# A change to a kernel

A Trainium2 kernel in raw Bass. Each change is traced through the code before it is run; then its result is given, and at the end why.

## The inputs

From the reference program:

~~~python
D_MODEL = 1024
BATCH = 1
SEQ = 256
DEPTH = 2
PLE_DIM = 256
EPS = 1e-6
CHUNK = 64
ROPE_THETA = 10000.0
RET_HEADS = 4
RET_DK = 128
RET_DV = 256
RET_QK = RET_HEADS * RET_DK
RET_V = RET_HEADS * RET_DV
GDN_HEADS = 8
GDN_DK = 128
GDN_DV = 128
GDN_QK = GDN_HEADS * GDN_DK
GDN_V = GDN_HEADS * GDN_DV
GDN_CONV_DIM = 2 * GDN_QK + GDN_V
CONV_WIDTH = 4
D_FF = 2816
N_EXPERTS = 8
TOP_K = 2
D_FF_EXPERT = 1408
N_DENSE = (DEPTH + 1) // 2
N_MOE = DEPTH // 2
OFF_RQ = RET_QK
OFF_RK = OFF_RQ + RET_QK
OFF_RV = OFF_RK + RET_V
OFF_RG = OFF_RV + RET_V
OFF_GQKV = OFF_RG + GDN_CONV_DIM
OFF_GZ = OFF_GQKV + GDN_V
OFF_GA = OFF_GZ + GDN_HEADS
OFF_GB = OFF_GA + GDN_HEADS
OFF_MG_RET = OFF_GB + D_MODEL
D_IN = OFF_MG_RET + D_MODEL
SPLIT_IDX = (OFF_RQ, OFF_RK, OFF_RV, OFF_RG, OFF_GQKV, OFF_GZ, OFF_GA, OFF_GB, OFF_MG_RET)
N_MIXERS = 2
N_A_LAYERS = (DEPTH + 1) // 2
N_B_LAYERS = DEPTH // 2
HG_EXPAND = 128
HG_HEADS = D_MODEL // HG_EXPAND
HG_KDIM = HG_EXPAND
HG_CHUNK = 32
def setup_inputs(seed=0):
    out = dict(first_inputs(seed))
    for name, value in second_inputs(seed + 1).items():
        if name != "x":
            out[name + "_2"] = value
    return out
def setup_inputs(seed=0):
    import zlib
    import numpy as np
    out = dict(_drawn_inputs(seed))
    spreads = {}
    factors = {'norm_ple': 8.0}
    for name, (base, spread) in spreads.items():
        noise = np.random.default_rng([zlib.crc32(name.encode()), seed]).standard_normal(out[name].shape)
        drawn = base * np.exp(spread * noise) if base else spread * noise
        out[name] = jnp.asarray(drawn.astype(out[name].dtype))
    for name, factor in factors.items():
        out[name] = (out[name] * factor).astype(out[name].dtype)
    return out
~~~

## The kernel

This version passes the check below. Parts that the changes do not touch are left out, as marked.

~~~python
from contextlib import ExitStack
import numpy as np
import concourse.bass as bass
from concourse import mybir
F32 = mybir.dt.float32
U32 = mybir.dt.uint32
I32 = mybir.dt.int32
ALU = mybir.AluOpType
ACT = mybir.ActivationFunctionType
AX = mybir.AxisListType.X
P = 128
T = 256
# ... lines 13 to 18 left out
GH = 8
HALF = 4
# ... lines 21 to 27 left out
HG_C = 32
# ... lines 29 to 32 left out
def shape_constants():
# ... lines 34 to 55 left out
    c["hg"] = ((i[:, None] <= i[None, :]) & (i[:, None] // HG_C == i[None, :] // HG_C)).astype(f)
# ... lines 57 to 77 left out
def host_layout(x):
# ... lines 79 to 84 left out
    for l in range(DEPTH):
# ... lines 86 to 91 left out
        b[f"alog{l}"] = np.broadcast_to(x["a_log"][l][None, :], (P, GH))
        b[f"dtb{l}"] = np.broadcast_to(x["dt_bias"][l][None, :], (P, GH))
# ... lines 94 to 101 left out
def build(nc, columns, ins, out, unit_freed):
    ctx = ExitStack()
    with ctx:
# ... lines 105 to 137 left out
        hsum, hms, hrs = small_tile(16), small_tile(16), small_tile(16)
# ... lines 139 to 151 left out
        psum_full = sem("psum_full")
        act_step, dve_step, pool_step = sem("act_step"), sem("dve_step"), sem("pool_step")
# ... lines 154 to 157 left out
        nat_ready, t_by_dve, t_by_act = sem("nat_ready"), sem("t_by_dve"), sem("t_by_act")
# ... lines 159 to 167 left out
        hn_sq, hn_ms, hn_rs = sem("hn_sq"), sem("hn_ms"), sem("hn_rs")
# ... lines 169 to 177 left out
        hg_q, hg_f, hg_lb, hg_ff, hg_ln, hg_b, hg_exp, hg_mul, hg_nat, hg_a, hg_s, hg_lo = (
            sem(n) for n in ("hg_q", "hg_f", "hg_lb", "hg_ff", "hg_ln", "hg_b", "hg_exp", "hg_mul", "hg_nat", "hg_a", "hg_s", "hg_lo"))
        at_v, at_s, at_p, at_t, at_o, at_lse, at_lo, at_part = (
            sem(n) for n in ("at_v", "at_s", "at_p", "at_t", "at_o", "at_lse", "at_lo", "at_part"))
        y_zero, gate_row, ple_out, plg_out, hg_v, hg_gt, tab_sin = (
            sem(n) for n in ("y_zero", "gate_row", "ple_out", "plg_out", "hg_v", "hg_gt", "tab_sin"))
# ... lines 184 to 209 left out
        def slab_list():
# ... lines 211 to 249 left out
            for l in range(DEPTH):
                if l % 2 == 0:
# ... lines 252 to 256 left out
                    halves("ho", ins["hgrn_w_out_2"][0])
# ... lines 258 to 350 left out
        def full(eng, name):
            eng.wait_ge(*full_at[name])
            return ps[slot_of[name]]
        def free(name):
            freed_now[name] = (name_of[id(last[0][0])], last[0][1])
# ... lines 356 to 359 left out
        def dstep(dve, i_):
            steps["dve"] += 1
            i_.then_inc(tick(dve_step), 1)
            dve.wait_ge(dve_step, steps["dve"])
# ... lines 364 to 377 left out
        def linear_t(pe, slab, unit, src=uT, first=None, early=False, between=None, ready=None):
            acc = take_unit(pe, unit)
            for half in range(2):
                if ready is not None:
                    ready(half)
# ... lines 383 to 392 left out
        def linear_t_tile(pe, acc, w, half, m, src, first=None):
# ... lines 394 to 697 left out
        def turn_pe(pe, name, src):
            pe.wait_ge(nat_ready, T_ORDER.index(name) + 1)
# ... lines 700 to 713 left out
        def halves_pe(pe, name, src, lo_ready, lo_n, slab, unit, dst, early=False):
# ... lines 715 to 729 left out
            pe.wait_ge(nat_ready, turned(name))
# ... lines 731 to 826 left out
        def rope_pool(pool, n, dst, cos, ready=None):
            pool.wait_ge(*((rope_in, n + 1) if ready is None else ready))
            pool.tensor_tensor(dst.rearrange("p (a t) -> p a t", a=4), rope_x[n % 2].rearrange("p (a t) -> p a t", a=4),
                               cos.unsqueeze(1).broadcast_to([P, 4, T]), ALU.mult).then_inc(tick(rope_cos), 1)
        def rope_dve(dve, n, dst, sin, half, scale=None, ready=None):
            dve.wait_ge(*((rope_in, n + 1) if ready is None else ready))
            if n:
                dve.wait_ge(rope_out, n)
            for a in (0, half):
                b = half - a
                i_ = dve.tensor_tensor(rope_tmp[a:a + half].rearrange("p (a t) -> p a t", a=4),
                                       rope_x[n % 2][b:b + half].rearrange("p (a t) -> p a t", a=4),
                                       sin[b:b + half].unsqueeze(1).broadcast_to([half, 4, T]), ALU.mult)
# ... lines 840 to 842 left out
            if scale is not None:
                dstep(dve, i_)
                d4 = dst.rearrange("p (a t) -> p a t", a=4)
                i_ = dve.tensor_tensor(d4, d4, scale.unsqueeze(1).broadcast_to([P, 4, T]), ALU.mult)
# ... lines 847 to 923 left out
        def mixer_tail_pe(pe, l):
# ... lines 925 to 949 left out
            for t in range(TT):
                acc = take_unit(pe, f"v{l}{t}")
                for n in range(GH):
# ... lines 953 to 957 left out
            pe.matmul(acc[:, 0:GH], triu, g0, start=True, stop=True)
            pe.matmul(acc[:, GH:2 * GH], ones, g0, start=True, stop=False)
            mm = pe.matmul(acc[:, GH:2 * GH], triu, g1, start=False, stop=True)
# ... lines 961 to 967 left out
            for j in range(2):
                linear_t(pe, f"wo{l}", f"wo{l}{j}", merged, early=bool(j),
                         ready=lambda half: pe.wait_ge(merged_out, 4 * l + 3 + half))
# ... lines 971 to 988 left out
        def solve_pe(pe, l, half):
            def spread(n):
                i = l * GH + n
# ... lines 992 to 998 left out
            def gram(n):
                i = l * GH + n
# ... lines 1001 to 1009 left out
            h0 = half * HALF
            spread(h0)
            for n in range(h0, h0 + HALF):
                if n + 1 < h0 + HALF:
                    spread(n + 1)
                gram(n)
                for i in range(2):
                    beside_pe(pe, l, 24 * half + 2 * (n - h0) + i)
# ... lines 1018 to 1046 left out
            for i in range(HALF):
                mm = pe.matmul(acc[:, i * P:(i + 1) * P], XT[:, i, :], vb[:, 0, (h0 + i) * P:(h0 + i + 1) * P],
# ... lines 1049 to 1052 left out
            for i in range(HALF):
# ... lines 1054 to 1057 left out
            for i in range(HALF):
                mm = pe.matmul(acc[:, i * P:(i + 1) * P], XT[:, HALF + i, :], vb[:, 1, (h0 + i) * P:(h0 + i + 1) * P],
# ... lines 1060 to 1063 left out
            for i in range(HALF):
# ... lines 1065 to 1070 left out
        def mixer_act(act, l):
# ... lines 1072 to 1124 left out
            for half in range(2):
                s = 2 * l + half
                for n in range(half * HALF, half * HALF + HALF):
                    i = l * GH + n
# ... lines 1129 to 1146 left out
            turn_lo_act(act, f"ogdn{l}", oT, col(f"gdn_gn{l}").broadcast_to([P, KT]))
# ... lines 1148 to 1184 left out
        def mixer_dve(dve, l):
# ... lines 1186 to 1208 left out
            def retention(what):
# ... lines 1210 to 1237 left out
                if n == RET_H - 1:
                    dve.nop().then_inc(tick(nat_ready), 1)
# ... lines 1240 to 1298 left out
            dve.tensor_tensor(g2(gx), ga, col(f"dtb{l}").unsqueeze(1).broadcast_to([P, TT, GH]), ALU.add).then_inc(tick(ab_x), 1)
# ... lines 1300 to 1308 left out
            i_ = dve.scalar_tensor_tensor(gbeta[:, :, 0:2].rearrange("p c t -> p t c"), g2(gx), -1.0,
                                     nea.unsqueeze(1).broadcast_to([P, TT, GH]), ALU.mult, ALU.mult)
# ... lines 1311 to 1317 left out
            for t in range(TT):
                unit = f"v{l}{t}"
                acc = full(dve, unit)
                i_ = dve.tensor_tensor(vb[:, t, :].rearrange("p (n c) -> p n c", c=P), acc[:, :].rearrange("p (n c) -> p n c", c=P),
                                       gbeta[:, :, 2 + t].unsqueeze(2).broadcast_to([P, GH, P]), ALU.mult)
# ... lines 1323 to 1331 left out
            turn_hi_dve(dve, f"ogdn{l}", oT, col(f"gdn_gn{l}").broadcast_to([P, KT]))
# ... lines 1333 to 1376 left out
        def solve_dve(dve, l, half):
            s = 2 * l + half
            h0 = half * HALF
            def decay(n):
# ... lines 1381 to 1384 left out
                dve.tensor_scalar(d[:, T:384], acc[:, P:T], gcn[:, GH + n:GH + n + 1], 0.0, ALU.subtract, ALU.min).then_inc(tick(dec_arg), 1)
                dve.tensor_tensor(kb[n % 2], cv[:, 8 + n, :], acc[:, 512:768], ALU.mult).then_inc(tick(kb_out), 1)
                free(unit)
            decay(h0)
            for n in range(h0, h0 + HALF):
                if n + 1 < h0 + HALF:
# ... lines 1391 to 1393 left out
                dve.wait_ge(dec_mask, 2 * (l * GH + n) + 2)
                dve.tensor_tensor(AT[:, n - h0, :], acc[:, 0:384], decS[n % 2], ALU.mult).then_inc(tick(a_out), 1)
                dve.tensor_tensor(QK[:, n - h0, :], acc[:, 512:896], decI[n % 2], ALU.mult).then_inc(tick(a_out), 1)
# ... lines 1397 to 1400 left out
            idb = ident.unsqueeze(1).broadcast_to([P, 8, P])
# ... lines 1402 to 1431 left out
            dve.nop().then_inc(tick(nat_ready if half else gdn_lo), 1)
        def head_norm_dve(dve, n, unit, gated, hsqr):
# ... lines 1434 to 1438 left out
            i_ = dve.tensor_tensor(hsqr.rearrange("p (n c) -> p n c", c=P), acc[:, :].rearrange("p (n c) -> p n c", c=P),
                                   hrs[:, 0:8].unsqueeze(2).broadcast_to([P, 8, P]), ALU.mult)
            dstep(dve, i_)
            free(unit)
            src = hsqr.rearrange("p (t n c) -> p t n c", n=4, c=P) if len(gated.shape) == 4 else hsqr.rearrange("p (n c) -> p n c", c=P)
            dstep(dve, dve.tensor_tensor(gated, gated, src, ALU.mult))
        def head_norm_pool(pool, n):
            pool.wait_ge(hn_ms, n + 1)
            pool.tensor_tensor(hrs[:, 0:8], hms[:, 0:8], mhalf[:, 0:8], ALU.pow).then_inc(tick(hn_rs), 1)
        def heads_pool(pool, n, k0, k1):
            pool.wait_ge(hn_ms, n + 1)
            pool.tensor_tensor(hrs[:, k0:k1], hms[:, k0:k1], mhalf[:, k0:k1], ALU.pow).then_inc(tick(hn_rs), 1)
        def mixer_pool(pool, l):
# ... lines 1452 to 1459 left out
            def spread(n):
                if l * GH + n >= 2:
                    pool.wait_ge(kb_out, l * GH + n - 1)
                pool.tensor_copy(bc[n % 2], gbeta[:, n, :].unsqueeze(2).broadcast_to([P, 4, P])).then_inc(tick(ab_bc), 1)
            spread(0)
            for half in range(2):
                s = 2 * l + half
                h0 = half * HALF
                for n in range(h0, h0 + HALF):
                    i = l * GH + n
                    if n + 1 < h0 + HALF:
# ... lines 1471 to 1476 left out
                pool.wait_ge(a_out, 2 * (l * GH + h0 + HALF))
                for lev in range(7):
# ... lines 1479 to 1482 left out
                    m = col(f"mg{lev}").unsqueeze(1).broadcast_to([P, HALF, P])
                    pool.tensor_tensor(CT[:, 0:HALF, :], AT[:, :, 0:P], m, ALU.mult)
                    pool.tensor_tensor(CT[:, HALF:8, :], AT[:, :, T:384], m, ALU.mult).then_inc(tick(c_out), 1)
                if half == 0:
                    spread(HALF)
# ... lines 1488 to 1619 left out
        def quad_up_dve(dve, name, e, g, before_last=None, after_last=None):
# ... lines 1621 to 1643 left out
            hg = hid_of(name, e, g).rearrange("p a t -> p (a t)")
            if name == "ffn1":
                dstep(dve, dve.tensor_tensor(sil[:, 0:n * T], sil[:, 0:n * T], both_t[:, 0:n * T], ALU.mult))
                i_ = dve.tensor_tensor(hid[g][:, 0:n, :], sil[:, 0:n * T].rearrange("p (a t) -> p a t", t=T),
                                       gateb[:, e:e + 1, :].broadcast_to([P, n, T]), ALU.mult)
            else:
                i_ = dve.tensor_tensor(hg, sil[:, 0:n * T], both_t[:, 0:n * T], ALU.mult)
# ... lines 1651 to 2223 left out
        def moe_dve(dve):
# ... lines 2225 to 2234 left out
            other, own = l2.unsqueeze(2).broadcast_to(full4), l2.unsqueeze(3).broadcast_to(full4)
            dve.tensor_tensor(four(gt4), other, own, ALU.is_gt)
            dstep(dve, dve.tensor_tensor(four(eq4), other, own, ALU.is_equal))
            low = col("low").rearrange("p (r e) -> p r e", e=EXPERTS).unsqueeze(1).broadcast_to(full4)
# ... lines 2239 to 2255 left out
            dstep(dve, dve.tensor_tensor(cmp8, key.unsqueeze(1).broadcast_to(full3), key.unsqueeze(2).broadcast_to(full3), ALU.is_gt))
            dstep(dve, dve.tensor_reduce(rank8, cmp8, AX, ALU.add))
            dstep(dve, dve.tensor_tensor(oh8, rank8.unsqueeze(1).broadcast_to(full3),
                                         col("order", 0, 8).unsqueeze(2).broadcast_to(full3), ALU.is_equal))
            dstep(dve, dve.tensor_tensor(ix8, oh8, col("order", 0, 8).unsqueeze(1).broadcast_to(full3), ALU.mult))
            dstep(dve, dve.tensor_reduce(ixs, ix8, AX, ALU.add))
            dve.tensor_copy(by_rank, ixs).then_inc(tick(rt_idx), 1)
            oh4 = oh8.unsqueeze(1).broadcast_to(full4)
            per_e = lambda x: x.rearrange("p (t e) -> p t e", t=TT).unsqueeze(2).broadcast_to(full4)
# ... lines 2265 to 2330 left out
        def moe_pool(pool):
            stat_pool(pool, "ffn1")
            pool.wait_ge(rt_l, 1)
            pool.tensor_copy(gbc, pg[:, :, 0:N_WIDE].unsqueeze(3).broadcast_to([P, TT, N_WIDE, P])).then_inc(tick(gate_b), 1)
# ... lines 2335 to 2393 left out
        def ple_dve(dve, l):
# ... lines 2395 to 2402 left out
            dve.tensor_tensor(plg[:, 0:4, :], acc[:, :].rearrange("p (k t) -> p k t", t=T),
                              rbs.unsqueeze(1).broadcast_to([P, 4, T]), ALU.mult).then_inc(tick(plg_raw), 1)
# ... lines 2405 to 2519 left out
        def post_dve(dve, name, following):
# ... lines 2521 to 2523 left out
            yg = yg_ffn if name in BLOCKED else yg_mix
            root_dve(dve, name)
            base = 4 * ["spost0", "spostf0", "spost1", "spostf1"].index(name)
            for i, (a, b) in enumerate(PARTS):
                c = slice(a * T, b * T)
                dve.wait_ge(y_out, base + i + 1)
                i_ = dve.tensor_tensor(yg[:, a:b, :], yg[:, a:b, :], rbs.unsqueeze(1).broadcast_to([P, b - a, T]), ALU.mult)
                dstep(dve, i_)
                dve.tensor_tensor(flat8(h)[:, c], flat8(h)[:, c], flat8(yg)[:, c], ALU.add).then_inc(tick(h_new), 1)
            if following is not None:
                n, sqb = SQ_ORDER.index(following), flat8(squares(following))
                dve.wait_ge(sq_done, 4 * n + 1)
                dstep(dve, dve.tensor_tensor(half_sum, sqb[:, 0:2 * T], sqb[:, 2 * T:4 * T], ALU.add))
                dve.tensor_tensor(sq_acc, half_sum[:, 0:T], half_sum[:, T:2 * T], ALU.add).then_inc(tick(sq_sum), 1)
        NC = T // HG_C
        hq = area(0, 2048).rearrange("p (k t) -> p k t", t=T)
        hk = area(2, 2048).rearrange("p (k t) -> p k t", t=T)
        hf = area(4, 2048).rearrange("p (k t) -> p k t", t=T)
        hv = area(6, 2048).rearrange("p (t d) -> p t d", t=TT)
        hg = area(8, 2048).rearrange("p (t d) -> p t d", t=TT)
        ki = area(10, 2048).rearrange("p (k t) -> p k t", t=T)
        ke = area(12, 2048).rearrange("p (k t) -> p k t", t=T)
        hb = area(14, 2048).rearrange("p (k t) -> p k t", t=T)
        kn = area(16, 2048).rearrange("p (t d) -> p t d", t=TT)
        aT = area(18, 2048).rearrange("p (t n c) -> p t n c", t=TT, c=P)
        S = [area(k, 1024).rearrange("p (n c) -> p n c", c=P) for k in (20, 2, 3, 4, 5, 14, 15, 21)]
        s_tmp = area(22, 1024).rearrange("p (n c) -> p n c", c=P)
        hsq2 = [area(23, 1024), area(10, 1024)]
        hcol = {4: 0, 5: 8, 6: 12}
        lasts = small_tile(GH * NC).rearrange("p (n c) -> p n c", c=NC)
        def final_pe(pe):
            pe.wait_ge(gsq_done, 1)
            stat_pe(pe, "final")
            spread_pe(pe, "smix0")
        def hgrn_pe(pe):
            quad_pe(pe, "hq", False, sums_ready=TQ_AT["smix0"], first="smix0", s1=area(22, 2048))
            quad_pe(pe, "hf", False)
            quad_pe(pe, "hv", True)
            quad_pe(pe, "hgt", True)
            pe.wait_ge(hg_mul, 6)
            for t in range(TT):
                acc = take_unit(pe, f"kn{t}")
                for n in range(GH):
                    mm = pe.transpose(acc[:, n * P:(n + 1) * P], ke[:, n, t * P:(t + 1) * P], ident)
                mm.then_inc(tick(psum_full), 1)
            for t in range(TT):
                acc = take_unit(pe, f"ha{t}")
                for n in range(GH):
                    c = slice(t * P, (t + 1) * P)
                    mm = pe.matmul(acc[:, n * P:(n + 1) * P], ki[:, n, c], hq[:, n, c], start=True, stop=True)
                mm.then_inc(tick(psum_full), 1)
            pe.wait_ge(hg_nat, 2)
            pe.wait_ge(hg_v, 1)
            def grow_state(c):
                t, r = c // 4, HG_C * (c % 4)
                acc_u = take_unit(pe, f"hu{c}", 2 + c % 2)
                for n in range(GH):
                    mm = pe.matmul(acc_u[:, n * P:(n + 1) * P], kn[r:r + HG_C, t, n * P:(n + 1) * P],
                                   hv[r:r + HG_C, t, n * P:(n + 1) * P], start=True, stop=True, tile_position=(r, 0))
                mm.then_inc(tick(psum_full), 1)
            def within(t):
                pe.wait_ge(hg_a, t + 1)
                acc = take_unit(pe, f"ho{t}", t)
                for n in range(GH):
                    pe.matmul(acc[:, n * P:(n + 1) * P], aT[:, t, n, :], hv[:, t, n * P:(n + 1) * P],
                              start=(n % 4 == 0), stop=True, skip_group_check=True)
            def across(c0, c1):
                t = c0 // 4
                acc = ps[slot_of[f"ho{t}"]]
                pe.wait_ge(hg_s, c1 - 1)
                for n in range(GH):
                    for c in range(c0, c1):
                        r = HG_C * (c % 4)
                        mm = pe.matmul(acc[r:r + HG_C, n * P:(n + 1) * P], hq[:, n, c * HG_C:(c + 1) * HG_C],
                                       S[c][:, n, :], start=False, stop=True, skip_group_check=True, tile_position=(0, r))
                current[0] = f"ho{t}"
                mm.then_inc(tick(psum_full), 1)
            within(0)
            grow_state(0)
            grow_state(1)
# ... lines 2604 to 2611 stand in the diff
            halves_pe(pe, "so0", hg, hg_lo, 1, "ho", "wo", oT, early=True)
            stat_pe(pe, "spost0")
        def hgrn_act(act):
            shift_act(act, "smix0", mod[:, 0:8])
            flat = lambda x, j: x[:, 4 * j:4 * j + 4, :].rearrange("p a t -> p (a t)")
            quad_snaps(act, "hq", snap_buffers(20))
            quad_done(act, "hq")
            for j in range(2):
                act.activation(flat(hq, j), flat(hq, j), ACT.Silu).then_inc(tick(hg_q), 1)
            quad_snaps(act, "hf", snap_buffers(20))
            quad_done(act, "hf")
            for j in range(2):
                act.activation(flat(hk, j), flat(hf, j), ACT.Sigmoid, scale=-1.0).then_inc(tick(hg_f), 1)
                act.activation(flat(hf, j), flat(hf, j), ACT.Sigmoid).then_inc(tick(hg_f), 1)
            quad_snaps(act, "hv", snap_buffers(20), ("P4", "P1"))
            for j in range(2):
                act.wait_ge(hg_ff, j + 1)
                act.activation(flat(hf, j), flat(hf, j), ACT.Ln).then_inc(tick(hg_ln), 1)
            quad_snaps(act, "hv", snap_buffers(20), ("P5", "P6"))
            for j in range(2):
                act.wait_ge(hg_b, 2 * j + 1)
                act.activation(flat(hf, j), flat(hb, j), ACT.Exp).then_inc(tick(hg_exp), 1)
                act.activation(flat(ki, j), flat(hb, j), ACT.Exp, scale=-1.0).then_inc(tick(hg_exp), 1)
                act.wait_ge(hg_b, 2 * j + 2)
                act.activation(flat(ke, j), flat(ke, j), ACT.Exp).then_inc(tick(hg_exp), 1)
            quad_snaps(act, "hgt", snap_buffers(20))
            quad_done(act, "hgt")
            act.activation(hg, hg, ACT.Silu).then_inc(tick(hg_gt), 1)
            for t in range(TT):
                act.activation(kn[:, t, :], full(act, f"kn{t}")[:, :], ACT.Copy).then_inc(tick(hg_nat), 1)
                free(f"kn{t}")
            for t in range(TT):
                act_sq = full(act, f"ho{t}")
                for part in ((0, 1024),) if t == 0 else ((0, 512), (512, 1024)):
                    act.activation(hsq2[t][:, part[0]:part[1]], act_sq[:, part[0]:part[1]], ACT.Square).then_inc(tick(hn_sq), 1)
            turn_lo_act(act, "so0", oT, col("hgng"))
            post_act(act, "spost0", ["wo0", "wo1"], grow)
        def hgrn_dve(dve):
            token_quad_dve(dve, "smix0")
            final_h_dve(dve)
            for part in (0, 1):
                quad_sums_dve(dve, "hq", part)
            dve.wait_ge(hg_lb, 2)
            dstep(dve, dve.reciprocal(lbr, lbe))
            dstep(dve, dve.tensor_tensor(lbr, lbe, lbr, ALU.mult))
            dstep(dve, dve.tensor_tensor(lbs, lbr, lbr, ALU.subtract))
            dstep(dve, dve.tensor_scalar(oml, lbs, -1.0, 1.0, ALU.mult, ALU.add))
            flat = lambda x, j: x[:, 4 * j:4 * j + 4, :].rearrange("p a t -> p (a t)")
            for part in (2, 3):
                quad_sums_dve(dve, "hq", part)
            dve.memset(aT.rearrange("p t n c -> p (t n c)"), 0.0)
            for which in ("11", "12", "21", "22"):
                quad_add_dve(dve, "hq", which, snap_buffers(20), hq)
            for part in range(4):
                quad_sums_dve(dve, "hf", part)
            for which in ("11", "12", "21", "22"):
                quad_add_dve(dve, "hf", which, snap_buffers(20), hf)
            for j in range(2):
                if j:
                    quad_sums_dve(dve, "hv", 0)
                dve.wait_ge(hg_f, 2 * j + 2)
                for n in range(4 * j, 4 * j + 4):
                    dve.tensor_scalar(hf[:, n, :], hf[:, n, :], oml[:, n:n + 1], lbs[:, n:n + 1], ALU.mult, ALU.add)
                    i_ = dve.tensor_scalar(hk[:, n, :], hk[:, n, :], oml[:, n:n + 1], None, ALU.mult)
                i_.then_inc(tick(hg_ff), 1)
            for part in (1, 2, 3):
                quad_sums_dve(dve, "hv", part)
            quad_add_dve(dve, "hv", "11", snap_buffers(20), hv)
            for j in range(2):
                dve.wait_ge(hg_ln, j + 1)
                for n in range(4 * j, 4 * j + 4):
                    i_ = dve.tensor_tensor_scan(hb[:, n, :], col("reset"), hf[:, n, :], 0.0, ALU.mult, ALU.add)
                i_.then_inc(tick(hg_b), 1)
                dve.wait_ge(hg_b, 2 * j + 1)
                bj = hb[:, 4 * j:4 * j + 4, :].rearrange("p n (c s) -> p (n c) s", s=HG_C)
                dve.tensor_tensor(ke[:, 4 * j:4 * j + 4, :].rearrange("p n (c s) -> p (n c) s", s=HG_C),
                                  bj[:, :, HG_C - 1:HG_C].broadcast_to([P, 4 * NC, HG_C]), bj, ALU.subtract).then_inc(tick(hg_b), 1)
            for which in ("12", "21", "22"):
                quad_add_dve(dve, "hv", which, snap_buffers(20), hv)
            dve.wait_ge(q_out, 4 * (quad_no["hv"] + 1))
            dve.nop().then_inc(tick(hg_v), 1)
            for part in range(4):
                quad_sums_dve(dve, "hgt", part)
            for j in range(2):
                dve.wait_ge(hg_exp, 3 * j + 1)
                dve.wait_ge(hg_q, j + 1)
                dve.tensor_copy(lasts[:, 4 * j:4 * j + 4, :], hf[:, 4 * j:4 * j + 4, :].rearrange("p n (c s) -> p n c s", s=HG_C)[:, :, :, HG_C - 1])
                dve.tensor_tensor(flat(hq, j), flat(hq, j), flat(hf, j), ALU.mult).then_inc(tick(hg_mul), 1)
                dve.wait_ge(hg_exp, 3 * j + 2)
                dve.tensor_tensor(flat(ki, j), flat(ki, j), flat(hk, j), ALU.mult).then_inc(tick(hg_mul), 1)
                dve.wait_ge(hg_exp, 3 * j + 3)
                dve.tensor_tensor(flat(ke, j), flat(ke, j), flat(hk, j), ALU.mult).then_inc(tick(hg_mul), 1)
            for which in ("11", "12", "21", "22"):
                quad_add_dve(dve, "hgt", which, snap_buffers(20), hg)
            for t in range(TT):
                unit = f"ha{t}"
                acc = full(dve, unit)
                m = col("hg").bitcast(U32).unsqueeze(1).broadcast_to([P, GH, P])
                dve.copy_predicated(aT[:, t], m, acc[:, :].rearrange("p (n c) -> p n c", c=P)).then_inc(tick(hg_a), 1)
                free(unit)
            def state(c):
                unit = f"hu{c}"
                acc = full(dve, unit)
                v = acc[:, :].rearrange("p (n c) -> p n c", c=P)
                if c == 0:
                    dve.tensor_copy(S[1], v).then_inc(tick(hg_s), 1)
                    free(unit)
                    dve.wait_ge(hg_s, 1)
                    return
                dstep(dve, dve.tensor_tensor(s_tmp, S[c], lasts[:, :, c:c + 1].broadcast_to([P, GH, P]), ALU.mult))
                dve.tensor_tensor(S[c + 1], s_tmp, v, ALU.add).then_inc(tick(hg_s), 1)
                free(unit)
                dve.wait_ge(hg_s, c + 1)
            def head_sums(n, t, h0, h1):
                k = hcol[n]
# ... lines 2727 to 2755 stand in the diff
            post_dve(dve, "spost0", "sffn0")
        PAIRS = GH // 2
        cos2, sin2 = area(24, T), area(24.25, T)
        ang, kf = area(24.5, T), area(24.75, T)
        posi = kf.bitcast(I32)
        aq, ak = ([area(6 * (g % 2) + o, 2048).rearrange("p (k t) -> p k t", t=T) for g in range(3)] for o in (0, 2))
        av = [area(6 * (g % 2) + 4, 2048).rearrange("p (t d) -> p t d", t=TT) for g in range(3)]
        ao = [area(12 + 2 * g, 2048).rearrange("p (t d) -> p t d", t=TT) for g in range(3)]
        xf_ = xn.rearrange("p t d -> p (t d)")
        nmx, zs, rz, wg = (xf_[:, 1536 + 48 * k:1584 + 48 * k] for k in range(4))
        mx3, wsum = (xf_[:, 1792 + 16 * k:1808 + 16 * k] for k in range(2))
        def w_pair(x, j):
            return x.rearrange("p (g n) -> p g n", g=3)[:, :, 4 * j:4 * j + 4]
        ss = [area(18, 768).rearrange("p (n c) -> p n c", n=2), area(21, 768).rearrange("p (n c) -> p n c", n=2)]
        pt = [xf_[:, 768 * k:768 * (k + 1)].rearrange("p (n c) -> p n c", n=2) for k in range(2)]
        PHASES = ("P4", "P1", "P2", "P5", "P6", "P3", "P7")
        def attention_order():
            def phases(g, which):
                order = ("P1", "P2", "P4") + PHASES[3:] if (g, which) == (0, 0) else PHASES
                return [("ph", g, which, p) for p in order]
            steps_ = [("s", 0), ("s", 1), ("t", 0), ("s", 2), ("t", 1), ("o", 0), ("s", 3), ("t", 2), ("o", 1), ("t", 3), ("o", 2), ("o", 3)]
            seq = phases(0, 0) + phases(0, 1) + phases(0, 2)
            beside = {0: {"P1": "s1", "P2": "t0", "P6": "s2 t1", "P3": "o0", "P7": "s3"},
                      1: {"P4": "t2", "P5": "o1", "P6": "t3", "P3": "o2", "P7": "o3"}}
            for g in range(2):
                seq.append(("s", g, 0, None))
                for which in range(2):
                    for step in phases(g + 1, which):
                        seq.append(step)
                        seq += [(w[0], g, int(w[1]), None) for w in beside[which].get(step[3], "").split()]
                for step in phases(g + 1, 2):
                    seq.append(step)
                    if g == 1 and step[3] in ("P5", "P3"):
                        seq.append(("s", 2, ("P5", "P3").index(step[3]), None))
            return seq + [(w, 2, pr, None) for w, pr in steps_[2:]]
        AT_SEQ = attention_order()
        at_sums = [area(16 + 0.5 * i, 512).rearrange("p (k t) -> p k t", t=P) for i in range(4)]
        at_snap = [area(k, 512) for k in (23, 23.5, 24.5, 25)]
        rope_pair = [v.rearrange("p (a t) -> p a t", t=T) for v in rope_x]
        def rope_ready(g, j):
            return q_out, 4 * quad_no[f"at{g}{j // 2}"] + 2 + 2 * (j % 2)
        ROPE0 = 2 * DEPTH
        def chunk_dst(g, j):
            return (aq, aq, ak, ak)[j][g][:, 4 * (j % 2):4 * (j % 2) + 4, :].rearrange("p a t -> p (a t)")
        def attn_pe(pe):
            stat_pe(pe, "smix1")
            quad_slot = 2 if slot_of["stsmix1"] < 2 else 0
            ready, slot = {}, [2 - quad_slot]
            def other_slot():
                slot[0] = 2 * (2 - quad_slot) + 1 - slot[0]
                return slot[0]
            for what, g, j, p in AT_SEQ:
                i = g * PAIRS + j
                if what == "ph":
                    if p == ("P1" if g + j == 0 else "P4"):
                        first = dict(first="smix1", s1=area(14, 2048), sums_ready=TQ_AT["smix1"]) if g + j == 0 else {}
                        ready = dict(quad_phases_pe(pe, f"at{g}{j}", j == 2, sums=at_sums, slots=(quad_slot + 1, quad_slot), **first))
                    ready[p]()
                elif what == "s":
                    pe.wait_ge(rope_out, ROPE0 + 4 * g + 4)
                    acc = take_unit(pe, f"as{g}{j}", other_slot())
                    for n in range(2):
                        q, k = aq[g][:, 2 * j + n, :], ak[g][:, 2 * j + n, :]
                        pe.matmul(acc[:, n * 512:n * 512 + P], q[:, 0:P], k[:, 0:P], start=True, stop=True)
                        mm = pe.matmul(acc[:, n * 512 + P:n * 512 + 384], q[:, P:T], k, start=True, stop=True)
                    mm.then_inc(tick(psum_full), 1)
                elif what == "t":
                    pe.wait_ge(at_p, i + 1)
                    acc = take_unit(pe, f"aw{g}{j}", other_slot())
                    for n in range(2):
                        for b in range(3):
                            mm = pe.transpose(acc[:, n * 512 + b * P:n * 512 + (b + 1) * P], ss[j % 2][:, n, b * P:(b + 1) * P], ident)
                    mm.then_inc(tick(psum_full), 1)
                else:
                    pe.wait_ge(at_t, i + 1)
                    pe.wait_ge(q_out, 4 * (quad_no[f"at{g}2"] + 1))
                    acc = take_unit(pe, f"ao{g}{j}", other_slot())
                    for n in range(2):
                        p_ = pt[j % 2][:, n, :]
                        v = av[g][:, :, (2 * j + n) * P:(2 * j + n + 1) * P]
# ... lines 2836 to 2874 left out
        def attn_dve(dve):
# ... lines 2876 to 2891 left out
            w4 = lambda x: x.rearrange("p (n t) -> p t n", t=TT).unsqueeze(3)
            pair_of = lambda x, j: x[:, :, j * 256:(j + 1) * 256].rearrange("p t (n c) -> p t n c", c=P)
            def pair_exponents(j):
# ... lines 2895 to 2899 left out
                dve.tensor_tensor(w_pair(wg, j), m.unsqueeze(1).broadcast_to([P, 3, 4]), w_pair(nmx, j),
                                  ALU.subtract).then_inc(tick(at_part), 1)
            def pair_weights(j):
# ... lines 2903 to 2915 left out
                dstep(dve, dve.tensor_tensor(w_pair(wg, j), w_pair(wg, j), s_.unsqueeze(1).broadcast_to([P, 3, 4]), ALU.mult))
                for g in range(2):
                    o = pair_of(ao[g], j)
                    i_ = dve.tensor_tensor(o, o, w4(wg[:, g * 16 + 4 * j:g * 16 + 4 * j + 4]).broadcast_to([P, TT, 2, P]), ALU.mult)
                dstep(dve, i_)
                dstep(dve, dve.tensor_tensor(pair_of(ao[0], j), pair_of(ao[0], j), pair_of(ao[1], j), ALU.add))
            def turn_rope(g, j):
                if g + j == 0:
                    dve.wait_ge(rope_tab, 1)
                rope_dve(dve, ROPE0 + 4 * g + j, chunk_dst(g, j), sin2, 32, ready=rope_ready(g, j))
            for what, g, j, p in AT_SEQ:
# ... lines 2927 to 2948 left out
                elif what == "s":
# ... lines 2950 to 2954 left out
                    m = col(f"at{g}").unsqueeze(1).broadcast_to([P, 2, 384])
# ... lines 2956 to 2966 left out
                elif what == "o":
# ... lines 2968 to 2975 left out
                    i_ = dve.tensor_tensor(dst, src, w4((wg if g == 2 else rz)[:, c:c + 4]).broadcast_to([P, TT, 2, P]), ALU.mult)
                    i_.then_inc(tick(at_o), 1)
                    free(unit)
                    if g == 2:
                        dve.wait_ge(at_o, 2 * PAIRS + j + 1)
                        i_ = dve.tensor_tensor(pair_of(ao[0], j), pair_of(ao[0], j), pair_of(ao[2], j), ALU.add)
                        if j % 2:
                            i_.then_inc(tick(nat_ready if j == 3 else at_lo), 1)
# ... lines 2984 to 3143 left out
def layout(inputs):
# ... lines 3145 to 3154 left out
    arrays["crow"] = np.ascontiguousarray(np.broadcast_to(x["c_2"], (P, D)))
# ... lines 3156 to 3159 left out
    arrays["pos"] = np.ascontiguousarray(np.broadcast_to(x["positions_2"], (P, T)))
# ... lines 3161 to 3176 left out
~~~

## The check

Each version is built for the chip and then run in the instruction-level simulator with its race detector on. The run must end, and the outputs must be finite and agree with the reference within bounds. A version can fail by a data race, a semaphore race, a deadlock, NaN or inf, wrong values, a read of memory that it has not written, or a refusal by the build. The simulator fills memory that was never written with NaN and refuses most reads of bytes that still belong to an earlier tile.

## Change 1, to the kernel above

~~~diff
--- before.py
+++ after.py
@@ -2604,8 +2604,9 @@
             within(1)
             for c in range(2, 4):
                 grow_state(c)
+            grow_state(4)
             across(1, 4)
-            for c in range(4, NC - 1):
+            for c in range(5, NC - 1):
                 grow_state(c)
             across(4, NC)
             next_slot[0] = 2
@@ -2727,29 +2728,32 @@
                 dve.wait_ge(hn_sq, n + 1)
                 dstep(dve, dve.tensor_reduce(hsum[:, k:k + h1 - h0], hsq2[t][:, h0 * P:h1 * P].rearrange("p (n c) -> p n c", c=P), AX, ALU.add))
                 dve.tensor_scalar(hms[:, k:k + h1 - h0], hsum[:, k:k + h1 - h0], 1.0 / P, EPS, ALU.mult, ALU.add).then_inc(tick(hn_ms), 1)
-            def head_gate(n, t, h0, h1, ready):
+            def head_gate(t, h0, h1):
+                if t + h0 == 0:
+                    dve.wait_ge(hg_gt, 1)
+                acc = full(dve, f"ho{t}")
+                return dve.tensor_tensor(hg[:, t, h0 * P:h1 * P], hg[:, t, h0 * P:h1 * P], acc[:, h0 * P:h1 * P], ALU.mult)
+            def head_scale(n, t, h0, h1, ready):
                 k = hcol[n]
                 dve.wait_ge(hn_rs, n + 1)
-                acc = full(dve, f"ho{t}")
-                heads = lambda x: x[:, h0 * P:h1 * P].rearrange("p (n c) -> p n c", c=P)
-                i_ = dve.tensor_tensor(heads(hsq2[t]), heads(acc), hrs[:, k:k + h1 - h0].unsqueeze(2).broadcast_to([P, h1 - h0, P]), ALU.mult)
-                dstep(dve, i_)
-                if h1 == GH:
-                    free(f"ho{t}")
-                dve.wait_ge(hg_gt, 1)
-                i_ = dve.tensor_tensor(hg[:, t, h0 * P:h1 * P], hg[:, t, h0 * P:h1 * P], hsq2[t][:, h0 * P:h1 * P], ALU.mult)
-                dstep(dve, i_)
+                gated = hg[:, t, h0 * P:h1 * P].rearrange("p (n c) -> p n c", c=P)
+                dstep(dve, dve.tensor_tensor(gated, gated, hrs[:, k:k + h1 - h0].unsqueeze(2).broadcast_to([P, h1 - h0, P]), ALU.mult))
                 if ready is not None:
                     dve.nop().then_inc(tick(ready), 1)
             for c in range(NC - 2):
                 state(c)
             head_sums(4, 0, 0, GH)
             state(NC - 2)
-            head_gate(4, 0, 0, GH, None)
+            dstep(dve, head_gate(0, 0, GH))
+            free("ho0")
+            head_scale(4, 0, 0, GH, None)
             head_sums(5, 1, 0, HALF)
+            dstep(dve, head_gate(1, 0, HALF))
+            head_scale(5, 1, 0, HALF, hg_lo)
             head_sums(6, 1, HALF, GH)
-            head_gate(5, 1, 0, HALF, hg_lo)
-            head_gate(6, 1, HALF, GH, nat_ready)
+            dstep(dve, head_gate(1, HALF, GH))
+            free("ho1")
+            head_scale(6, 1, HALF, GH, nat_ready)
             turn_hi_dve(dve, "so0", oT, col("hgng"))
             for part in range(2):
                 sums_dve(dve, "sffn0", 0, 0, part)
~~~

### Trace

1. The diff, in order.
 - `hgrn_pe`: `grow_state(4)` moves ahead of `across(1, 4)`, and the later loop becomes `range(5, NC - 1)`. Touches unit hu4 in slot 2, `psum_full`, and the order against ho0 in slot 0.
 - `hgrn_dve`: `head_gate` now multiplies `hg` by PSUM directly and returns the instruction. `hg_gt` is waited on only when `t + h0 == 0`.
 - New `head_scale` waits on `hn_rs`, scales `hg` in place and increments `ready`. The write of `hsq2` goes.
 - Call order: gate and free of ho0, then scale 4; sums 5, gate, scale 5 with `hg_lo`; sums 6, gate, free of ho1, scale 6 with `nat_ready`.

2. The state units. NC = 256 // 32 = 8. The old order was hu0, hu1, then `within(1)`, hu2, hu3, across(1,4), hu4, hu5, hu6, across(4,8). The new one is hu2, hu3, hu4, across(1,4), hu5, hu6, across(4,8). No c is lost or doubled: 2 and 3, then 4, then 5 and 6. Slots from `2 + c % 2` are hu2 in 2, hu3 in 3, hu4 in 2, hu5 in 3, hu6 in 2, so each slot keeps its old sequence.

3. Can PE wait for ever at hu4? Slot 2 must be freed by `state(2)`, which needs hu2 full and `S[2]`, made by `state(1)` from hu1. All of those matmuls are ahead of hu4 on PE. `across(1, 4)` then waits `hg_s` >= 3, which is also `state(2)`. hu5 needs `state(3)`, which needs hu3. hu6 needs `state(4)`, which needs hu4. `across(4, NC)` waits `hg_s` >= 7, that is `state(6)`, behind `head_sums(4, ...)`. That call waits for the ACT square of ho0, and ho0 was announced by across(1,4). No cycle among these.

4. Does the moved increment confuse the counts on `psum_full`? All increments shown come from PE matmuls, which the Trainium skill's TensorE page says complete in program order. The names are resolved through `full_at`, and `across` sets `current[0] = f"ho{t}"` before its tick, so hu4's taking between within and across does not mislabel ho0. The passing code already had hu2 and hu3 between them, which exercises that same line. ACT's wait for ho0 merely counts hu4 as well, and hu4 needs nothing from ACT's square.

5. Data read by the early hu4. c = 4 gives t = 1, r = 0, so `kn[0:32, 1, ...]` and `hv[0:32, 1, ...]`. `pe.wait_ge(hg_nat, 2)` covers both kn tiles and `hg_v` covers hv, both ahead of any `grow_state`. Its output lies in slot 2, apart from ho0 in slot 0 and ho1 in slot 1, so its `start=True` does not clear the bits that ho0's open group needs.

6. The first gate. `head_gate(0, 0, GH)` has t + h0 = 0 and waits `hg_gt` >= 1, so ACT's in-place Silu over all of `hg` is finished. The later gates follow on the same DVE queue after that wait, so one wait suffices for t = 1 too. The operands are `hg[:, 0, 0:1024]` in SBUF and `acc[:, 0:1024]` in PSUM, both [128, 1024] fp32, with one PSUM input and SBUF output, legal for VectorE.

7. Is PSUM ho0 read by two engines at once? ACT's square of ho0 is one part, tick 5 on `hn_sq`. `head_sums(4, ...)` waits `hn_sq` >= 5 before the gate is issued, so ACT is out. `full(dve, "ho0")` also orders PE's writes.

8. The more delicate place is ho1. `head_sums(5, 1, 0, HALF)` waits only `hn_sq` >= 6, after which `head_gate(1, 0, HALF)` reads `acc[:, 0:512]`. ACT may still be squaring `act_sq[:, 512:1024]`. Before, sums 6 had waited for 7 first. Is this a bank conflict? 512 fp32 is 2 KiB, one bank. The slot's 1024 columns start on a bank boundary, which `start=(n % 4 == 0)`, with its starts at columns 0 and 512, relies on. DVE is in the first bank and ACT in the second, and the PSUM page of the Trainium skill permits different banks. The second-half gate comes after sums 6 waits `hn_sq` >= 7. Closed.

9. Freeing. `dstep(dve, head_gate(0, 0, GH))` increments and waits `dve_step`, then `free("ho0")` records that tick, so the read is over. ACT's read precedes it through `hn_sq`. For ho1 the free follows the second-half gate; the first-half gate was waited on earlier and both ACT squares are behind `hn_sq` 7.

10. In-place scaling. The gate is a completed write through `dstep` before `head_scale` reads `hg`, so the same-engine read-after-write has its semaphore. `hrs[:, k:k + h1 - h0]` with k = 0, 8, 12 and widths 8, 4, 4 is reached after `hn_rs` >= 5, 6, 7. The gated view is [P, 8 or 4, 128] and the broadcast matches. Arithmetic: silu(g)·o·r in place of silu(g)·(o·r), equal up to fp32 rounding, and `head_sums` still reads the untouched squares.

11. Does the new wait for `hn_rs` 6, ahead of `hn_ms` 7, stall? Pool's calls are left out, but `heads_pool(pool, n, k0, k1)` waits only `hn_ms` n + 1 and increments once, and 5 and 6 have separate columns. With `hn_ms` at 6 the n = 5 call can run. ACT's second square precedes `turn_lo_act` on its queue, so sums 6 is not held by the turn.

12. `hg_lo` now fires before sums 6. Could the turn then overwrite `hsq2[1][:, 512:1024]` while DVE reduces it? The old `head_gate(6, ...)` read and wrote those very bytes and read ho1's second half after `hg_lo`, with no other wait between, so an overlap with the turn's target would have been exposed already. PE needs the low heads of both t: `hg[:, 0, :]` and `hg[:, 1, 0:512]` are scaled and waited on by then. The later DVE writes are to columns 512 and up. The nop's increments follow a `dstep`, so the data is complete.

13. Forecast. The riskiest new access is DVE reading ho1's first half beside ACT's square of the second half; the split at column 512, a bank edge, closes it. The earlier hu4 closes on `state(2)`'s free. Only Pool's and `halves_pe`'s unseen lines leave doubt. A pass is expected.

Verdict before the run: it passes the check (chance of passing: 91 in 100).

### Result

The version passed the check. It also gave the right result on a Trainium2 chip.

## Why change 1 passed

A near version failed with a data race:

~~~text
PsumBankConflict: PSUM bank conflict (core 0): Activation READ(ps1) and the earlier DVE READ(ps1) both use PSUM bank 2, partitions 0-31, and nothing orders them: the earlier instruction is DVE instruction #1151 and engine Activation is only synchronized with DVE instructions through #1148.
Prior Instruction I-14911 : DVE TensorTensor wait:S[psum_full]>=209 out=[dt.float32@work_set+9216:[[26624, 128], [1, 512]]] in=[dt.float32@work_set+9216:[[26624, 128], [1, 512]], dt.float32@ps1_set:[[1024, 128], [1, 512]]] op=AluOpType.mult  update:S[dve_step]++1
[cut]
~~~

From that version to this one:

~~~diff
--- before.py
+++ after.py
@@ -2748,10 +2748,10 @@
             free("ho0")
             head_scale(4, 0, 0, GH, None)
+            head_sums(5, 1, 0, HALF)
             dstep(dve, head_gate(1, 0, HALF))
-            head_sums(5, 1, 0, HALF)
+            head_scale(5, 1, 0, HALF, hg_lo)
             head_sums(6, 1, HALF, GH)
             dstep(dve, head_gate(1, HALF, GH))
             free("ho1")
-            head_scale(5, 1, 0, HALF, hg_lo)
             head_scale(6, 1, HALF, GH, nat_ready)
             turn_hi_dve(dve, "so0", oT, col("hgng"))
~~~

The place most likely to break is `head_gate(1, 0, HALF)`, where DVE reads `ho1` columns 0 to 511 in PSUM while ACT squares the same unit in two parts, `(0, 512), (512, 1024)`. `full(dve, "ho1")` orders DVE only after PE's writes; it says nothing about ACT's reads.

The line that keeps it right is `dve.wait_ge(hn_sq, n + 1)` in `head_sums(5, 1, 0, HALF)`, called just before the gate. It puts DVE's read behind ACT's first square. ACT's second square may still run, but 512 fp32 are 2 KiB, so it reads the next bank. The second-half gate stands behind `head_sums(6, ...)` in the same way.

The near version calls the gate before `head_sums(5, ...)`. Its message names a DVE TensorTensor mult waiting `S[psum_full]>=209`, reading `ps1_set:[[1024, 128], [1, 512]]`, and an Activation read of ps1 in bank 2 that nothing orders against it. The Activation is likely the first-half square, since its own line is cut. The rule, from the PSUM skill page and the message: two engines must not access one bank and quadrant at once, two reads included. The near version has no chip run shown.

The trace in hindsight. Step 8 decided it: `hn_sq` >= 6 orders ACT's first square before the gate, and the second square is in another bank. Step 7 does the same for ho0 with `hn_sq` >= 5.

Step 12 rests partly on a comparison, "would have been exposed already", with the lines of `halves_pe` and `turn_lo_act` left out. Step 11 rests on Pool's calls, also left out. The pass settles both doubts for the simulator, and the chip run gave the right result. Recounted, hu2 to hu6 fall in slots 2, 3, 2, 3, 2, and `hrs` columns begin at 0, 8 and 12, as stated. One detail of step 12 is wrong: it says that no other wait stood between `hg_lo` and the old `head_gate(6, ...)` accesses, but that call first waited for `hn_rs` and, through `full`, for `psum_full`. Neither is a wait on the turn, so the comparison stands.

To carry over. When a Vector read of PSUM is moved earlier beside a Scalar read of the same unit, check that a wait orders the two per bank and quadrant: a wait for the TensorE write does not cover two readers.
